# A change to a kernel

A Trainium2 kernel in Tile. Each change is traced through the code before it is run; then its result is given, and at the end why.

## The inputs

From the reference program:

~~~python
D_MODEL = 1024
BATCH = 1
SEQ = 1024
DEPTH = 1
N_HEADS = 8
N_KV_HEADS = 2
HEAD_DIM = 64
ATTN_WIDTH = N_HEADS * HEAD_DIM
KV_WIDTH = N_KV_HEADS * HEAD_DIM
WINDOW = 128
ATTN_BLOCK = 128
CONV_CH = 512
CONV_WIDTH = 31
Q_END = ATTN_WIDTH
K_END = Q_END + KV_WIDTH
V_END = K_END + KV_WIDTH
CONV_END = V_END + 2 * CONV_CH
IN_WIDTH = CONV_END + 2 * D_MODEL
N_EXPERTS = 32
TOP_K = 4
D_EXPERT = D_MODEL
SWIGLU_ALPHA = 1.702
SWIGLU_LIMIT = 7.0
MOE_BLOCK = 128
LN_EPS = 1e-5
DEEPNORM_ALPHA = (2 * DEPTH) ** 0.25
DEEPNORM_BETA = (8 * DEPTH) ** -0.25
kernel_name = "hybrid_swa_sink_conformer_moe_deepnorm"
_drawn_inputs = setup_inputs
def setup_inputs(seed: int = 0) -> dict:
    key = jax.random.key(seed)
    ks = jax.random.split(key, 24)
    def nrm(k, shape, scale):
        return jax.random.normal(k, shape, jnp.float32) * scale
    x = nrm(ks[0], (BATCH, SEQ, D_MODEL), 1.0)
    col_scale = jnp.ones((IN_WIDTH,), jnp.float32).at[K_END:V_END].set(DEEPNORM_BETA)
    w_in = nrm(ks[1], (DEPTH, D_MODEL, IN_WIDTH), D_MODEL ** -0.5) * col_scale
    b_in = nrm(ks[2], (DEPTH, IN_WIDTH), 0.02)
    attn_sinks = nrm(ks[3], (DEPTH, N_HEADS), 0.5)
    w_attn_br = nrm(ks[4], (DEPTH, ATTN_WIDTH, D_MODEL), ATTN_WIDTH ** -0.5 * DEEPNORM_BETA)
    conv_w = nrm(ks[5], (DEPTH, CONV_WIDTH, CONV_CH), CONV_WIDTH ** -0.5)
    conv_b = nrm(ks[6], (DEPTH, CONV_CH), 0.02)
    conv_ln_g = 1.0 + nrm(ks[7], (DEPTH, CONV_CH), 0.02)
    conv_ln_b = nrm(ks[8], (DEPTH, CONV_CH), 0.02)
    w_conv_br = nrm(ks[9], (DEPTH, CONV_CH, D_MODEL), CONV_CH ** -0.5 * DEEPNORM_BETA)
    b_conv_br = nrm(ks[10], (DEPTH, D_MODEL), 0.02)
    w_o = nrm(ks[11], (DEPTH, D_MODEL, D_MODEL), D_MODEL ** -0.5 * DEEPNORM_BETA)
    ln1_g = 1.0 + nrm(ks[12], (DEPTH, D_MODEL), 0.02)
    ln1_b = nrm(ks[13], (DEPTH, D_MODEL), 0.02)
    w_router = nrm(ks[14], (DEPTH, D_MODEL, N_EXPERTS), D_MODEL ** -0.5)
    b_router = nrm(ks[15], (DEPTH, N_EXPERTS), 0.01)
    w_up = nrm(ks[16], (DEPTH, N_EXPERTS, D_MODEL, 2 * D_EXPERT), D_MODEL ** -0.5)
    b_up = nrm(ks[17], (DEPTH, N_EXPERTS, 2 * D_EXPERT), 0.02)
    w_down = nrm(ks[18], (DEPTH, N_EXPERTS, D_EXPERT, D_MODEL), D_EXPERT ** -0.5 * DEEPNORM_BETA)
    b_down = nrm(ks[19], (DEPTH, N_EXPERTS, D_MODEL), 0.02)
    ln2_g = 1.0 + nrm(ks[20], (DEPTH, D_MODEL), 0.02)
    ln2_b = nrm(ks[21], (DEPTH, D_MODEL), 0.02)
    return {"x": x, "w_in": w_in, "b_in": b_in, "attn_sinks": attn_sinks, "w_attn_br": w_attn_br,
            "conv_w": conv_w, "conv_b": conv_b, "conv_ln_g": conv_ln_g, "conv_ln_b": conv_ln_b,
            "w_conv_br": w_conv_br, "b_conv_br": b_conv_br, "w_o": w_o, "ln1_g": ln1_g, "ln1_b": ln1_b,
            "w_router": w_router, "b_router": b_router, "w_up": w_up, "b_up": b_up,
            "w_down": w_down, "b_down": b_down, "ln2_g": ln2_g, "ln2_b": ln2_b}
def setup_inputs(seed=0):
    import zlib
    import numpy as np
    out = dict(_drawn_inputs(seed))
    spreads = {}
    factors = {'b_in': 5.049,
     'attn_sinks': 8.0,
     'conv_b': 5.464,
     'conv_ln_g': 7.29,
     'conv_ln_b': 8.0,
     'b_conv_br': 3.73,
     'b_router': 4.316,
     'b_up': 8.0,
     'b_down': 6.532,
     'ln2_g': 2.951,
     'ln2_b': 2.749}
    for name, (base, spread) in spreads.items():
        noise = np.random.default_rng([zlib.crc32(name.encode()), seed]).standard_normal(out[name].shape)
        drawn = base * np.exp(spread * noise) if base else spread * noise
        out[name] = jnp.asarray(drawn.astype(out[name].dtype))
    for name, factor in factors.items():
        out[name] = (out[name] * factor).astype(out[name].dtype)
    return out
~~~

## The kernel

This version passes the check below. Parts that the changes do not touch are left out, as marked.

~~~python
import math
from contextlib import ExitStack
import concourse.bass as bass
import concourse.tile as tile
from concourse import mybir
from concourse.masks import make_identity
from concourse._compat import with_exitstack
F32 = mybir.dt.float32
F32R = mybir.dt.float32r
BF16 = mybir.dt.bfloat16
I32 = mybir.dt.int32
U32 = mybir.dt.uint32
# ... lines 13 to 15 left out
PSUM = bass.MemoryType.PSUM
DRAM = bass.MemoryType.DRAM
P = 128
S = 1024
D = 1024
NB = 8
KC = 8
NE = 32
TOPK = 4
# ... lines 25 to 39 left out
NORD = 7
MID = 16
T_AT, RT, LOG, SEL = (18, 22), 2, 6, 9
TQ = 9
TA, TB, TC, TD, TE = 0, 2, 3, 7, 2
AHEAD = 6
BROW, BC, ACTB, XG = 2, 3, 3, 3
# ... lines 47 to 56 stand in the diff
                              ln1_b, w_router, b_router, w_up, b_up, w_down, b_down, ln2_g, ln2_b, out):
    nc = tc.nc
    x, w_in, b_in = x[0], w_in[0], b_in
    w_attn_br, w_conv_br, w_o = w_attn_br[0], w_conv_br[0], w_o[0]
    conv_w, w_router = conv_w[0], w_router[0]
    w_up, b_up, w_down, b_down = w_up[0], b_up[0], w_down[0], b_down[0]
    out = out[0]
    const = ctx.enter_context(tc.tile_pool(name="const", bufs=1))
    dram = ctx.enter_context(tc.tile_pool(name="dram", bufs=1, space=DRAM))
    ident = const.tile([P, P], F32, name="ident")
    make_identity(nc, ident)
    eps_t = const.tile([P, 1], F32, name="eps_t")
    nc.vector.memset(eps_t, EPS)
    hd = dram.tile([S + 3 * P, D], F32, name="hd")
    yd = dram.tile([S + 3 * P, D], F32, name="yd")
    bud = {w: dram.tile([NE, 2 * D], F32, name=f"bud{w}") for w in (P, 32)}
    xti = dram.tile([P, 2], I32, name="xti")
    tab = dram.tile([NE * TR, 2], F32, name="tab")
    def split(hi, lo, src):
        nc.scalar.activation(hi, src, AF.Copy)
        nc.vector.tensor_tensor(lo, src, hi.bitcast(F32), op=ALU.subtract)
# ... lines 78 to 81 left out
    def acc(name):
        return ps.tile([P, 512], F32, name=name, tag="acc", bufs=5)
    def trp(name):
        return ps.tile([P, 512], F32, name=name, tag="tr", bufs=3)
    class Expert:
        def __init__(self, pfx, cap, ev, idx, fast=True):
            self.pfx, self.cap, self.ev = pfx, cap, ev
            self.m, self.gi, self.si = idx
            full, rest = divmod(cap, P)
            self.full = full
            self.blocks = [(P, i * P) for i in range(full)]
            c = full * P
            for w in (64, 32):
                if rest & w:
# ... lines 96 to 101 stand in the diff
            self.xg, self.x = {}, {}
            self.act = {}
            self.aT = {}
            self.ys = {}
            self.brow = {}
        def t(self, tag, name, shape, dt=F32, bufs=2):
            return mo.tile(list(shape), dt, name=f"{self.pfx}{name}", tag=tag, bufs=bufs)
        def fetch(self, row=None):
            if row is None:
                row = self.ev(nc.gpsimd) * TR
            for i, (w, c) in enumerate(self.blocks):
                for g in range(P // w):
                    nc.gpsimd.dma_start(self.m[g * w:(g + 1) * w, i, :], tab[bass.ds(row + c, w), :])
        def indices(self):
            r = slice(0, self.nb)
            nc.vector.tensor_copy(self.gi[:, r], self.m[:, r, 0])
            for i, (w, c) in enumerate(self.blocks):
                if w < P:
                    nc.vector.tensor_scalar(self.si[:, i:i + 1], self.m[:, i, 0:1], float(P // w),
                                            (g32 if w == 32 else g64), op0=ALU.mult, op1=ALU.add)
        def gather(self, i):
            w = self.blocks[i][0]
            xg = self.xg[i] = self.t("xg", f"xg{i}", [P, D], bufs=XG)
            nc.gpsimd.indirect_dma_start(out=xg[:w, :], out_offset=None, in_=hd[:, :],
                                         in_offset=bass.IndirectOffsetOnAxis(ap=self.gi[:w, i:i + 1], axis=0))
        def x_T(self, i):
            w = self.blocks[i][0]
            if w == P and self.split:
                self.x[i] = tuple(self.t(f"x{a}{w}", f"x{a}{i}", [P, KC, w], F32R) for a in "hl")
# ... lines 131 to 133 left out
            for k0 in range(0, KC, n):
                t = trp(f"{self.pfx}xt{i}{k0}")
                for k in range(n):
                    nc.tensor.transpose(t[:, k * w:(k + 1) * w], self.xg[i][:w, (k0 + k) * P:(k0 + k + 1) * P],
                                        ident[:w, :w])
# ... lines 139 to 141 left out
                else:
                    nc.scalar.activation(self.x[i][0][:, k0:k0 + n, :], tv, AF.Copy)
        def load(self, s):
            ev = self.ev()
            self.raw[s], self.held[s] = [], []
            for h in range(2):
                raw = self.wslot(s, f"w{s}{h}")
                if s < 8:
                    v, k = s // 4, 2 * (s % 4) + h
                    src = w_up[bass.ds(ev, 1), k * P:(k + 1) * P, v * S:(v + 1) * S]
                else:
                    src = w_down[bass.ds(ev, 1), (s - 8) * 256:(s - 7) * 256, :].rearrange(
                        "e (p j) n -> p (e j) n", j=2)[:, h, :]
                nc.sync.dma_start(raw, src)
                self.raw[s].append(raw)
        def wslot(self, s, name, dt=F32):
            early = [j for j in wfree if (j in wraw) == (name[0] == "w")]
            i = early[0] if early else wfree[0]
            wfree.remove(i)
            wraw.discard(i)
            self.held[s].append(i)
            return mo.tile([P, D], dt, name=f"{self.pfx}{name}", tag=f"W{i}", bufs=1)
        def split_w(self, s, h):
            if self.split:
# ... lines 166 to 168 left out
                if not self.keep:
                    wraw.add(self.held[s][0])
                    wfree.append(self.held[s].pop(0))
                self.hi.setdefault(s, []).append(hi)
                self.lo.setdefault(s, []).append(lo)
        def load_row(self, u):
            if any(w == P for w, c in self.blocks):
                row = self.brow[u] = self.t("brow", f"br{u}", [1, 512], bufs=BROW)
                nc.gpsimd.dma_start(row, bud[P][bass.ds(self.ev(nc.gpsimd), 1), u * 512:(u + 1) * 512])
        def load_bias(self, v):
            for i, (w, c) in enumerate(self.blocks):
                if w < P:
                    ng = P // w
                    bg = self.bias[v, i] = self.t(f"bg{w}", f"bg{i}{v}", [P, 8 * w])
                    src = bud[P if w == 64 else 32][bass.ds(self.ev(nc.gpsimd), 1), v * S:(v + 1) * S].rearrange(
                        "e (g n) -> e g n", g=ng)
                    for g in range(ng):
                        nc.gpsimd.dma_start(bg[g * w:(g + 1) * w], src[:, g].to_broadcast([w, 8 * w]))
        def bias_of(self, u):
            if u in self.brow:
                bc = self.t("bc", f"bc{u}", [P, 512], bufs=BC)
                nc.gpsimd.partition_broadcast(bc, self.brow.pop(u))
                for i, (w, c) in enumerate(self.blocks):
                    if w == P:
                        self.bias[u // 2, i, u % 2] = bc
        def mm(self, s, before=None, between=None):
            if s < 8 and s % 4 == 0 or s == 8:
                self.acc = [[acc(f"{self.pfx}{'d' if s == 8 else 'u'}{s}{i}{h}") for h in range(2 if w == P else 1)]
                            for i, (w, c) in enumerate(self.blocks)]
            raw, hi, lo = self.raw.pop(s), self.hi.pop(s, None), self.lo.pop(s, None)
            order = list(range(self.nb))[::-1 if s % 2 else 1]
            for n, i in enumerate(order):
                w, c = self.blocks[i]
                if between and n and s % 2 == 0 and w < P and self.blocks[order[n - 1]][0] == P:
                    between()
                    between = None
                if before:
# ... lines 206 to 212 stand in the diff
                        terms = [(lhs[0], hi[kk]), (lhs[0], lo[kk]), (lhs[1], hi[kk])]
# ... lines 214 to 220 stand in the diff
                    else:
                        for j, (a, b) in enumerate(terms):
                            for g in range(ng):
                                if s < 8 and w == 32:
                                    rhs = b.rearrange("p (a f b t) -> p a b f t", a=2, b=2, t=2)[:, g // 2, g % 2]
                                else:
                                    rhs = b[:, g * 8 * w:(g + 1) * 8 * w]
                                nc.tensor.matmul(self.acc[i][0][g * w:(g + 1) * w, :8 * w], a[:, k, :], rhs,
                                                 start=st and j == 0, stop=sp and j == len(terms) - 1)
            wfree.extend(self.held.pop(s))
            return between
        def swiglu(self, v, i, h=0):
            w = self.blocks[i][0]
# ... lines 234 to 237 left out
            nc.vector.tensor_tensor(tt, self.acc[i][h][:, :n], self.bias[(v, i, h) if w == P else (v, i)], op=ALU.add)
            sg = self.t("sg", f"sg{v}{i}{h}", [P, n // 2])
            nc.scalar.activation(sg, tt[:, 0::2], AF.Sigmoid, scale=SWA)
# ... lines 241 to 245 left out
        def swiglus(self, v):
            for i, (w, c) in reversed(list(enumerate(self.blocks))):
                for h in range(2 if w == P else 1):
                    self.swiglu(v, i, h)
        def act_T(self, v, i):
            w = self.blocks[i][0]
            if v == 0:
                if w == P and self.split:
                    self.aT[i] = tuple(self.t(f"a{a}{w}", f"a{a}{i}", [P, KC, w], F32R) for a in "hl")
                else:
                    self.aT[i] = (self.t(f"ah{w}", f"ar{i}", [P, KC, w]),)
            t = trp(f"{self.pfx}aT{i}{v}")
            nq = w // 32
            k0 = 4 * v
            av = self.act[v, i].rearrange("p (g f j) -> p g j f", f=P, j=min(w // 32, 2))
            for q in range(nq):
                nc.tensor.transpose(t[:, q * P:(q + 1) * P], av[:, q // 2, q % 2, :] if w == P else av[:, 0, q, :],
                                    ident)
# ... lines 264 to 266 left out
            else:
                tv = t[:, :nq * P].rearrange("p (k t) -> p k t", t=w)
                dst = [a[:, k0:k0 + 4, :] for a in self.aT[i]]
            if len(dst) == 2:
                split(dst[0], dst[1], tv)
            else:
                nc.scalar.activation(dst[0], tv, AF.Copy)
        def scale_out(self, i):
            w = self.blocks[i][0]
            n = D * w // P
            ys = self.ys[i] = self.t(f"ys{w}", f"ys{i}", [P, n])
            for h, a in enumerate(self.acc[i]):
                m = min(n, 512)
                nc.scalar.activation(ys[:, h * m:(h + 1) * m], a[:, :m], AF.Copy, scale=self.m[:, i, 1:2])
        def scatter(self):
            for i, (w, c) in enumerate(self.blocks):
                ix = self.gi[:, i:i + 1]
                if w < P or i:
                    ix = self.si[:, i:i + 1]
                if w == P and i:
                    nc.gpsimd.tensor_copy(ix, self.gi[:, i:i + 1])
                s = nc.gpsimd.indirect_dma_start(out=yd.rearrange("t (c d) -> (t c) d", c=P // w),
                                                 out_offset=bass.IndirectOffsetOnAxis(ap=ix, axis=0),
                                                 in_=self.ys.pop(i), in_offset=None, compute_op=ALU.add)
                if self.full > 1 and w == P:
                    tc.declare_no_dep(s.ins, group=f"add{self.pfx}", reason="a token has one slot of an expert")
                    tc.add_to_no_dep_group(f"add{self.pfx}", s.ins)
    with ExitStack() as dctx:
        dn = dctx.enter_context(tc.tile_pool(name="dn", bufs=1))
        wctx = ExitStack()
        wp = wctx.enter_context(tc.tile_pool(name="wp", bufs=2))
        ps = dctx.enter_context(tc.tile_pool(name="ps", bufs=1, space=PSUM))
        dctx.enter_context(tc.manual_schedule())
        def slot(tag, name, dt=F32, shape=(P, S)):
            return dn.tile(list(shape), dt, name=name, tag=tag)
        def mmps(name):
            return ps.tile([P, 512], F32, name=name, tag="mm", bufs=3)
        def tmp(name, shape=(P, S)):
            return wp.tile(list(shape), F32, name=name, tag="tmp", bufs=4)
# ... lines 306 to 330 left out
        def in_cols(*cols):
            n = P // len(cols)
            return [((slice(None), slice(None), slice(i * n, (i + 1) * n)),
                     w_in[:, c0:c0 + n].rearrange("(k p) n -> p k n", p=P)) for i, c0 in enumerate(cols)]
        U = []
        xin = []
        def load_x(b):
            t = slot(f"O{b}", f"xin{b}")
            nc.sync.dma_start(t, x[b * P:(b + 1) * P, :])
            xin.append(t)
        QM = dn.tile([P, KC, S], F32, name="qkv", tag="QM")
# ... lines 342 to 356 left out
        def post_q(c):
            def post(h, sl, t):
                nc.scalar.activation(Q[c][:, sl], t, AF.Identity, bias=bq[:, c:c + 1])
            return post
        def post_k(h, sl, t):
            nc.scalar.activation(KT[:, sl], t, AF.Identity, bias=bin_c(4))
        vf = []
        def post_v(h, sl, t):
            if h == 0:
                vf.append(tmp("v"))
            nc.scalar.activation(vf[0][:, sl], t, AF.Identity, bias=bin_c(5))
        A, SG = [], {}
        def post_ug(c):
            def post(h, sl, t):
                if h == 0:
                    SG[c] = tmp(f"sg{c}")
                nc.scalar.activation(SG[c][:, sl], t, AF.Sigmoid, bias=bin_c(10 + c))
# ... lines 374 to 379 left out
        GT, M, GB = {}, [], {}
        def post_ga(c):
            def post(h, sl, t):
                if h == 0:
                    GT[c] = tmp(f"gt{c}")
                nc.scalar.activation(GT[c][:, sl], t, AF.Sigmoid, bias=bin_c(14 + c))
            return post
        def post_ya(c):
            def post(h, sl, t):
                if not M:
                    M.append(dn.tile([P, KC, S], F32, name="merged", tag="QM"))
                nc.vector.tensor_tensor(M[0][:, c, sl], t, GT[c][:, sl], op=ALU.mult)
            return post
        def post_gb(c):
            def post(h, sl, t):
                if h == 0:
                    GB[c] = slot(f"O{c}", f"gb{c}")
                nc.scalar.activation(GB[c][:, sl], t, AF.Sigmoid, bias=bin_c(22 + c))
# ... lines 398 to 406 left out
        U.append(Unit("uk", in_cols(Q_END), KC, X, post_k))
        U.append(Unit("uvv", in_cols(K_END), KC, X, post_v))
        for c in range(4):
            U.append(Unit(f"ug{c}", in_cols(V_END + 512 + c * P), KC, X, post_ug(c)))
            U.append(Unit(f"uv{c}", in_cols(V_END + c * P), KC, X, post_uv(c)))
            if c == 0:
                for q in range(4):
                    U.append(Unit(f"uq{q}", in_cols(q * 64, (q + 4) * 64), KC, X, post_q(q)))
# ... lines 415 to 420 left out
        for c in range(KC):
            U.append(Unit(f"gb{c}", in_cols(C_END + D + c * P), KC, X, post_gb(c)))
        for c in range(KC):
            U.append(Unit(f"yb{c}", [(slice(None), w_conv_br[:, cols(c)].rearrange("(c p) n -> p c n", p=P))], 4,
                          lambda: (ZH, ZL), post_yb(c)))
        def ahead(i):
            if i + 2 < len(U):
                U[i + 2].load()
            if i + 1 < len(U):
                U[i + 1].split()
        def run_unit(i, mid=None, hooks={}):
            ahead(i)
# ... lines 433 to 453 left out
        for c in range(4):
            a = slot(f"A{c}", f"a{c}", shape=(P, PAD + S))
            nc.gpsimd.memset(a[:, :PAD], 0.0)
            A.append(a)
# ... lines 458 to 465 left out
        for t in (hd, yd):
            for i in range(3):
                nc.gpsimd.dma_start(t[S + i * P:S + (i + 1) * P, :], zt)
# ... lines 469 to 471 left out
        nc.gpsimd.iota(it[:, :, 0], pattern=[[1, tq]], base=S, channel_multiplier=0,
# ... lines 473 to 476 left out
        nc.vector.tensor_copy(swap[:, 0:64], ident[:, 64:128])
        nc.vector.tensor_copy(swap[:, 64:128], ident[:, 0:64])
        def columns():
            t = ps.tile([P, 512], F32, name="pcol_ps", tag="o", bufs=1)
            nc.tensor.transpose(t[:, :50], prow, ident[:50, :50])
# ... lines 482 to 549 left out
        def scores(b, cs=(0, 2)):
            k0, W = keys(b)
# ... lines 552 to 569 left out
        def softmax(b):
            k0, W = keys(b)
# ... lines 572 to 579 left out
            for j in range(8):
                nc.scalar.activation(sc[j][:, :W], sc[j][:, :W], AF.Exp, bias=nm[:, j:j + 1],
                                     accum_out=dsum[:, j:j + 1])
            DS[b] = es, dsum
        def normalise(b):
            k0, W = keys(b)
# ... lines 586 to 741 left out
        M = M[0]
        wctx.close()
        wp = dctx.enter_context(tc.tile_pool(name="wp2", bufs=2, reuse_waits="tile"))
        rt = ctx.enter_context(tc.tile_pool(name="rt", bufs=1, side="right", reuse_waits="tile"))
        LG = []
        for i, ap in enumerate((ln1_g, ln1_b)):
            row = slot(f"C{i}", f"lrow{i}", shape=(1, D))
            nc.sync.dma_start(row, ap)
            bc = slot(f"A{i}", f"lbc{i}")
# ... lines 751 to 763 left out
        before = rt.tile([P, P], BF16, name="before")
        nc.gpsimd.memset(before, 1.0)
        nc.gpsimd.affine_select(before, before, pattern=[[1, P]], compare_op=ALU.is_gt, fill=0.0, base=0,
# ... lines 767 to 769 left out
        IDX = (rt.tile([P, NE, 4, 2], F32, name="slt"), rt.tile([P, NE, 4], I32, name="gi"),
               rt.tile([P, NE, 4], I32, name="si"))
# ... lines 772 to 776 left out
        for c in sorted(set(CAPS)):
            i, n = CAPS.index(c), CAPS.count(c)
            nc.gpsimd.memset(capr[:, i:i + n], float(c))
        id4 = wp.tile([P, NE], F32, name="id4", tag="id4", bufs=1)
        nc.gpsimd.tensor_copy(id4, ident[:, 0:NE])
        for g in range(1, P // NE):
            nc.gpsimd.tensor_tensor(id4, id4, ident[:, g * NE:(g + 1) * NE], op=ALU.add)
        ida = wp.tile([P, P], F32, name="ida", tag="ida", bufs=1)
        nc.gpsimd.tensor_scalar(ida, ident, ALPHA, None, op0=ALU.mult)
# ... lines 786 to 797 left out
        MS, ST, RG, WO, YB, DST = {}, {}, {}, {}, {}, {}
        def wo_split(b):
            MS[b] = tuple(wp.tile([P, KC, P], F32R, name=f"m{a}{b}", tag=f"w{a}") for a in "hl")
            split(MS[b][0], MS[b][1], M[:, :, b * P:(b + 1) * P])
        def wo_mm(b, h, mid={}):
# ... lines 803 to 805 left out
            for ml, W in ((MS[b][0], WH), (MS[b][0], WL), (MS[b][1], WH)):
                for k in range(KC):
                    nc.tensor.matmul(t, ml[:, k, :], W[k][:, sl], start=n == 0, stop=n == 3 * KC - 1)
# ... lines 809 to 811 left out
            if h == 0:
                ST[b] = wp.tile([P, 2, 6], F32, name=f"st{b}", tag="st")
            WO[b, h] = t
        def wo_post(b, h):
            sl = halves[h]
            nc.vector.scalar_tensor_tensor(HB[b][:, sl], HB[b][:, sl], ALPHA, WO[b, h], op0=ALU.mult, op1=ALU.add)
            nc.vector.bn_stats(ST[b][:, h, :], HB[b][:, sl])
        def ln1(b, mid=None):
            hb = HB[b]
            mv = wp.tile([P, 2], F32, name=f"mv{b}", tag="mv")
            nc.vector.bn_aggr(mv, ST[b])
            rstd = wp.tile([P, 1], F32, name=f"rstd{b}", tag="rstd")
            nc.scalar.activation(rstd, mv[:, 1:2], AF.Sqrt, bias=eps_t)
            if mid:
                mid()
            nc.vector.reciprocal(rstd, rstd)
            for sl in halves:
                nc.vector.scalar_tensor_tensor(hb[:, sl], hb[:, sl], mv[:, 0:1], LG[0][:, sl], op0=ALU.subtract, op1=ALU.mult)
# ... lines 830 to 834 left out
        def route_T(b, is_=range(2)):
# ... lines 836 to 838 left out
            for i in is_:
                t = ps.tile([P, 512], F32, name=f"hTp{b}{i}", tag="s", bufs=2)
                for k in range(4):
                    nc.tensor.transpose(t[:, k * P:(k + 1) * P], HB[b][:, (4 * i + k) * P:(4 * i + k + 1) * P], ident)
                nc.scalar.activation(hT[:, 4 * i:4 * i + 4, :], t.rearrange("p (k t) -> p k t", k=4), AF.Copy)
        def route(b):
            hT = HT.pop(b)
# ... lines 846 to 852 left out
        def select(b):
            t, part = LGP.pop(b)
# ... lines 855 to 858 left out
            ng, ex, es = sm(b, "ng", [1]), sm(b, "ex", [TOPK]), sm(b, "esum", [1])
            nc.vector.max(top, lgt)
            nc.vector.tensor_scalar(ng, top[:, 0:1], -1.0, None, op0=ALU.mult)
            nc.scalar.activation(ex, top[:, :TOPK], AF.Exp, bias=ng, accum_out=es)
# ... lines 863 to 865 left out
            nc.vector.tensor_tensor(e4, iota0[:, None, :].to_broadcast([P, TOPK, NE]),
                                    tif[:, :, None].to_broadcast([P, TOPK, NE]), op=ALU.is_equal)
            nc.vector.tensor_reduce(mk, e4.rearrange("p k e -> p e k"), axis=AX.X, op=ALU.add)
# ... lines 869 to 873 left out
            RG[b] = (e4, ex, es, tif)
        def rank(b):
            e4, ex, es, tif = RG[b]
            t = mmps(f"rkp{b}")
            nc.tensor.matmul(t[:, :NE], before, MSK[:, b, :], start=True, stop=b == 0)
            if b:
                nc.tensor.matmul(t[:, :NE], onesb, CM[:, b, :], start=False, stop=True)
            nc.vector.reciprocal(es, es)
            nc.vector.tensor_scalar(REC[:, b, :, 1], ex, es, None, op0=ALU.mult)
            e4r, rk, dst = sm(b, "e4r", [TOPK, NE]), sm(b, "rk", [TOPK]), sm(b, "dst", [TOPK], I32)
            nc.vector.tensor_tensor(e4r, e4, t[:, None, :NE].to_broadcast([P, TOPK, NE]), op=ALU.mult)
            nc.vector.tensor_reduce(rk, e4r, axis=AX.X, op=ALU.add)
            nc.vector.scalar_tensor_tensor(dst, tif, float(TR), rk, op0=ALU.mult, op1=ALU.add)
            RG[b], DST[b] = e4, dst
        def place(b):
            for k in range(TOPK):
                nc.gpsimd.tensor_scalar(REC[:, b, k, 0:1], prt, float(b * P), None, op0=ALU.add)
                i = nc.gpsimd.indirect_dma_start(out=tab[:, :], out_offset=bass.IndirectOffsetOnAxis(
                    ap=DST[b][:, k:k + 1], axis=0), in_=REC[:, b, k, :], in_offset=None)
                tc.declare_no_dep(i.ins, group="place", reason="every token has a slot of its own")
                tc.add_to_no_dep_group("place", i.ins)
        def weigh(b):
            e4 = RG[b]
            e4g, rg = sm(b, "e4g", [TOPK, NE]), sm(b, "rg", [3, NE], F32R)
            nc.vector.tensor_tensor(e4g, e4, REC[:, b, :, 1][:, :, None].to_broadcast([P, TOPK, NE]), op=ALU.mult)
            gt = sm(b, "gt", [NE])
            nc.vector.tensor_reduce(gt, e4g.rearrange("p k e -> p e k"), axis=AX.X, op=ALU.add)
            eng = nc.gpsimd if b < NB - 2 else nc.vector
            eng.tensor_copy(rg[:, 0:2, :], gt[:, None, :].to_broadcast([P, 2, NE]))
            eng.tensor_tensor(rg[:, 2, :], gt, rg[:, 0, :].bitcast(F32), op=ALU.subtract)
            RG[b] = rg
        def ranks_T(b):
            n = 3 * NE
            t = ps.tile([P, 512], F32, name=f"rgp{b}", tag="o", bufs=1)
            nc.tensor.transpose(t[:n, :P], RG[b].rearrange("p g e -> p (g e)").bitcast(F32), ident)
            nc.scalar.activation(RGT[:n, b, :], t[:n, :P], AF.Copy)
# ... lines 910 to 912 left out
        def y_init(b):
            yi = slot("O3" if b == NB - 1 else f"O{4 + b % 2}", f"yi{b}")
            for h, sl in enumerate(halves):
                nc.vector.scalar_tensor_tensor(yi[:, sl], HB[b][:, sl], ALPHA, YB[b, h], op0=ALU.mult, op1=ALU.add)
            (nc.sync if b < NB - 3 else nc.scalar).dma_start(yd[b * P:(b + 1) * P, :], yi)
        def y_ps(b, tag):
            for h, sl in enumerate(halves):
# ... lines 920 to 922 left out
        def y_out(b):
            yi = slot(f"O{4 + b % 2}", f"yi{b}")
            for h, sl in enumerate(halves):
                nc.scalar.activation(yi[:, sl], YB[b, h], AF.Copy)
            nc.scalar.dma_start(yd[b * P:(b + 1) * P, :], yi)
        small = lambda n, sh, dt=F32: rt.tile(list(sh), dt, name=n, tag=n)
# ... lines 929 to 934 left out
        def order():
# ... lines 936 to 941 left out
            nc.vector.tensor_reduce(erank, cmp, axis=AX.X, op=ALU.add)
# ... lines 943 to 947 left out
        nc.gpsimd.tensor_copy(bcol[:, 1, :], prt[:NE].to_broadcast([NE, P]))
        gated = [0]
        def expert_of(j):
            ev = {}
            def value(eng=None):
                key = gated[0], eng
                if key not in ev:
                    src = (ids, ids2)[gated[0]]
# ... lines 956 to 962 stand in the diff
            last = b == NB - 1
            if 1 <= b < NB - 2:
                wo_load(b + 2)
            wo_mm(b, 0, dict(zip(T_AT, (lambda: route_T(b - 1, (0,)), lambda: route_T(b - 1, (1,))))) if b else {})
            wo_post(b, 0)
            if b == 1:
                nc.scalar.activation(bd[:3 * NE], bdr[:3 * NE], AF.Copy)
                nc.gpsimd.tensor_tensor(bd[NE:2 * NE], bdr[NE:2 * NE], bd[NE:2 * NE].bitcast(F32), op=ALU.subtract)
            if not last:
                wo_split(b + 1)
            sel = {RT: lambda: ranks_T(b - 2) if b > 1 else None, LOG: lambda: route(b - 1), SEL: lambda: select(b - 1)} if b else {}
            if not last:
# ... lines 975 to 999 left out
        nc.scalar.activation(ids, t[0:1, 64:64 + NE], AF.Copy)
# ... lines 1001 to 1014 left out
        for e in ex[:2]:
            e.fetch()
            e.indices()
        t = ps.tile([P, 512], F32, name="ccol_ps", tag="o", bufs=1)
        ccol = small("ccol", [NE, 1])
        nc.tensor.matmul(t[:NE, 0:1], CM[:, NB, :], onesb[:, 0:1], start=True, stop=True)
        nc.vector.tensor_copy(ccol, t[:NE, 0:1])
    mctx = ExitStack()
    mo = mctx.enter_context(tc.tile_pool(name="mo", bufs=2, reuse_waits="tile"))
    ps = ctx.enter_context(tc.tile_pool(name="mps", bufs=2, space=PSUM, reuse_waits="tile"))
# ... lines 1025 to 1039 stand in the diff
                while t >= 0 and q < min(2 * t + AHEAD, 2 * total):
                    if q // 2 >= nl:
                        return free >= 2
                    e = G[q // 2][0]
                    if e.split:
                        free -= 2
                        if free < 0:
                            return False
                        free += not e.keep
                    q += 1
                if t >= 0:
                    e = G[t][0]
                    free += (6 if e.keep else 4) if e.split else 2
            return True
        def split_ahead(g, n=AHEAD):
            nonlocal nsplit
            while nsplit < min(2 * g + n, 2 * total):
                t = nsplit // 2
                G[t][0].split_w(G[t][1], nsplit % 2)
                nsplit += 1
        def load_ahead(g):
            nonlocal nloaded
            while nloaded < total and fits(g):
                G[nloaded][0].load(G[nloaded][1])
                nloaded += 1
        def overflow():
            t = trp("scnt_ps")
# ... lines 1067 to 1069 left out
            nc.vector.tensor_tensor(over, t[:, 0:NE], capr, op=ALU.subtract)
# ... lines 1071 to 1073 left out
            for m in range(1, S // P):
# ... lines 1075 to 1083 left out
            nc.vector.tensor_reduce(xcol[:, 1:2], cum2, axis=AX.X, op=ALU.add)
            nc.vector.tensor_tensor(cum, cum, nx, op=ALU.subtract)
# ... lines 1086 to 1088 left out
            nc.vector.tensor_reduce(xcol[:, 0:1], idr, axis=AX.X, op=ALU.add)
            nc.vector.tensor_tensor(cum, cum, nx, op=ALU.mult)
            nc.vector.tensor_reduce(xcol[:, 2:3], cum, axis=AX.X, op=ALU.add)
            nc.vector.scalar_tensor_tensor(xcol[:, 2:3], prt, float(P), xcol[:, 2:3], op0=ALU.mult, op1=ALU.add)
            nc.vector.scalar_tensor_tensor(xcol[:, 1:2], xcol[:, 0:1], float(TR), xcol[:, 2:3], op0=ALU.mult, op1=ALU.add)
            nc.vector.tensor_scalar(xcol[:, 1:2], xcol[:, 1:2], float(NE * TR - P), None, op0=ALU.min)
            xci = small("xci", [P, 2], I32)
# ... lines 1096 to 1126 stand in the diff
            if dve:
                st = mo.tile([P, 2, 6], F32, name=f"fst{b}", tag="fst")
                for h, sl in enumerate(HALVES):
                    nc.vector.bn_stats(st[:, h, :], y[:, sl])
                mv = mo.tile([P, 2], F32, name=f"fmv{b}", tag="fmv")
                nc.vector.bn_aggr(mv, st)
# ... lines 1133 to 1145 stand in the diff
            nc.scalar.activation(s[:, 3], s[:, 2], AF.Sqrt, bias=eps_t, scale=1.0 / D)
            nc.vector.reciprocal(s[:, 3], s[:, 3])
            for b in bs:
                y = FY.pop(b)
                nc.vector.scalar_tensor_tensor(y, y, F["s"][:, 3, b:b + 1], F["w", 1], op0=ALU.mult, op1=ALU.add)
                nc.sync.dma_start(out[b * P:(b + 1) * P, :], y)
        def fin_blocks(*bs):
            for b in bs:
                if b >= 0:
# ... lines 1155 to 1223 stand in the diff
            if not todo[g]:
                del todo[g]
            for f, a in fs:
                if of(f.__name__):
                    f(*a)
        for g in range(FIRST):
            G[g][0].load(G[g][1])
            nloaded += 1
        for e, i in blocks[:XG]:
            e.gather(i)
# ... lines 1234 to 1237 left out
        e = ex[0]
        e.x_T(0)
        split_ahead(-1)
        for g in sorted(g for g in todo if g < 0):
            behind(g)
        nc.vector.tensor_copy(bcol[:, 0, :], ccol[0:NE].to_broadcast([NE, P]))
        for g, (e, s) in enumerate(G):
            split_ahead(g)
            between = e.mm(s, (lambda i: e.x_T(i) if i else None) if g == 0 else None,
                           lambda: behind(g, lambda name: name in ("x_T", "act_T")))
            if between:
                between()
            if g == 200:
                overflow()
# ... lines 1252 to 1260 stand in the diff
        with tc.For_i(0, nxv, 1) as it:
            xe = mo.tile([1, 2], I32, name="xe", tag="xe")
            nc.sync.dma_start(xe, xti[bass.ds(it, 1), :])
            ev = {n: n.value_load(xe[0:1, 0:1], min_val=0, max_val=NE - 1) for n in (nc.sync, nc.gpsimd)}
            row = nc.gpsimd.value_load(xe[0:1, 1:2], min_val=0, max_val=NE * TR - P)
            idx = [mo.tile([P, 4, 2], F32, name="xm", tag="xm"), mo.tile([P, 4], I32, name="xgi", tag="xgi"), None]
            e = Expert("x", P, lambda eng=nc.sync: ev[eng], idx, fast=False)
            e.fetch(row)
            e.indices()
            e.gather(0)
            e.x_T(0)
            for s in range(12):
                e.load(s)
                e.mm(s)
                if s in (3, 7):
# ... lines 1276 to 1279 left out
                    e.act_T(s // 4, 0)
            e.scale_out(0)
            e.scatter()
        for b in range(NB):
            fin_load(b, f"W{b}", "ry")
# ... lines 1285 to 1287 left out
_INS = ['x', 'w_in', 'b_in', 'attn_sinks', 'w_attn_br', 'conv_w', 'conv_b', 'conv_ln_g', 'conv_ln_b', 'w_conv_br',
        'b_conv_br', 'w_o', 'ln1_g', 'ln1_b', 'w_router', 'b_router', 'w_up', 'b_up', 'w_down', 'b_down', 'ln2_g',
        'ln2_b']
_OUTS = [((1, S, D), 'float32')]
def kernel(**inputs):
# ... lines 1293 to 1299 left out
    for name in _INS:
        a = _np.ascontiguousarray(inputs[name])
        arrays[f"in_{name}_dram"] = a
        args.append(nc.dram_tensor(f"in_{name}_dram", a.shape, _mybir.dt.from_np(a.dtype), kind="ExternalInput").ap())
    for i, (shape, dtype) in enumerate(_OUTS):
        dt = _mybir.dt.from_np(_np.dtype(dtype))
        args.append(nc.dram_tensor(f"out_{i}_dram", shape, dt, kind="ExternalOutput").ap())
# ... lines 1307 to 1310 left out
~~~

## The check

Each version is built for the chip and then run in the instruction-level simulator with its race detector on. The run must end, and the outputs must be finite and agree with the reference within bounds. A version can fail by a data race, a semaphore race, a deadlock, NaN or inf, wrong values, a read of memory that it has not written, or a refusal by the build. The simulator fills memory that was never written with NaN and refuses most reads of bytes that still belong to an earlier tile. Tile gives a tile its slot at its first write; tiles of one tag take their slots in the order in which the code first writes them, while other ready work may be reordered; a deadlock over slots is found when the kernel is built.

## Change 1, to the kernel above

~~~diff
--- before.py
+++ after.py
@@ -47,10 +47,13 @@
 V_AT, S_AT = (2, 3, 4, 5, 7), (0, 3)
 CAPS = [320, 288, 256, 256, 256, 256, 192, 192, 192, 160, 160, 160, 160, 128, 128, 128,
         128, 128, 128, 96, 96, 96, 96, 96, 64, 64, 64, 64, 64, 64, 64, 64]
-PAIRS = [(6, 31), (1, 30), (13, 19), (2, 29), (9, 14), (3, 28), (10, 15), (0, 27), (21, 22), (4, 26), (8, 20), (16, 23),
-         (11, 17), (7, 24), (12, 18), (5, 25)]
+LANES = [([6, 7, 8, 9, 10, 11, 12], [13, 14, 15, 16, 17, 18, 31]),
+         ([0, 2, 1, 3, 4], [24, 19, 25, 20, 26, 21, 27, 22, 28, 23, 29, 30])]
+LAST = 5
+UNITS = {128: 12, 64: 8, 32: 5}
 TR = 9 * P
-FDVE = (0, 2, 5)
+FDVE = ()
+RING = 4
 @with_exitstack
 def kernel_body(ctx: ExitStack, tc: tile.TileContext, x, w_in, b_in, attn_sinks, w_attn_br,
                               conv_w, conv_b, conv_ln_g, conv_ln_b, w_conv_br, b_conv_br, w_o, ln1_g,
@@ -96,6 +99,7 @@
                     self.blocks.append((w, c))
                     c += w
             self.nb = len(self.blocks)
+            self.tail = False
             self.split = fast and full > 0
             self.keep = any(w < P for w, c in self.blocks)
             self.raw, self.held, self.hi, self.lo, self.bias = {}, {}, {}, {}, {}
@@ -206,7 +210,10 @@
                     before(i)
                 lhs = self.x[i] if s < 8 else self.aT[i]
                 ng = P // w
-                for kk in range(2):
+                by = [(kk, range(2)) for kk in range(2)]
+                if s == 11 and self.tail:
+                    by = [(kk, (h,)) for h in range(2) for kk in range(2)]
+                for kk, hs in by:
                     k = 2 * (s % 4) + kk if s < 8 else 2 * (s - 8) + kk
                     st, sp = k == 0, k == KC - 1
                     if w == P and self.split:
@@ -214,7 +221,7 @@
                     else:
                         terms = [(lhs[0], raw[kk])]
                     if w == P:
-                        for h in range(2):
+                        for h in hs:
                             for j, (a, b) in enumerate(terms):
                                 nc.tensor.matmul(self.acc[i][h], a[:, k, :], b[:, h * 512:(h + 1) * 512],
                                                  start=st and j == 0, stop=sp and j == len(terms) - 1)
@@ -956,7 +963,25 @@
                     ev[key] = (eng or nc.sync).value_load(src[0:1, j:j + 1], min_val=0, max_val=NE - 1)
                 return ev[key]
             return Expert(f"p{j}", CAPS[j], value, [t[:, j] for t in IDX])
-        ex = [expert_of(j) for pair in PAIRS for j in pair]
+        seq = []
+        for heavy, light in LANES:
+            hs, ls = ([(j, ph) for j in lane for ph in range(3)] for lane in (heavy, light))
+            work = lambda j: sum(UNITS[w] for w in (P,) * (CAPS[j] // P) + tuple(w for w in (64, 32) if CAPS[j] & w))
+            tot, done, n = sum(work(j) for j, ph in hs), 0, 0
+            for m, (j, ph) in enumerate(hs):
+                seq.append((j, ph))
+                done += work(j)
+                run = []
+                while n < len(ls) and not (ls[n][1] == 2 and (ls[n][0], 1) in run) and (not run or (
+                        len(ls) - n >= len(hs) - m and 2 * (n + 1) * tot <= 2 * len(ls) * done + 3 * tot)):
+                    run.append(ls[n])
+                    n += 1
+                seq += run
+            assert n == len(ls)
+        seq += [(LAST, ph) for ph in range(3)]
+        xj = {j: expert_of(j) for j, ph in seq}
+        ex = list(xj.values())
+        ex[-1].tail = True
         wo_load(2)
         wo_split(0)
         for b in range(NB):
@@ -1025,15 +1050,16 @@
     wfree, wraw = list(range(NSL)), set()
     with tc.manual_schedule():
         NS = 12
-        pairs = [(ex[n], ex[n + 1]) for n in range(0, NE, 2)]
-        G = [(e, 4 * ph + s) for pair in pairs[:-1] for ph in range(3) for e in pair for s in range(4)]
-        G += [(e, s) for e in pairs[-1] for s in range(NS)]
+        G = [(xj[j], 4 * ph + s) for j, ph in seq for s in range(4)]
         total = len(G)
         pos = {(e.pfx, s): g for g, (e, s) in enumerate(G)}
         nloaded = 0
+        kept = []
         nsplit = 0
         def fits(g):
             free, q, nl = len(wfree) - 2, nsplit, nloaded + 1
+            if g >= pos[last.pfx, 0] - 8:
+                free -= RING + 1 - len(kept)
             if free < 0:
                 return False
             for t in range(g + 1, total):
@@ -1096,31 +1122,25 @@
             nc.vector.tensor_copy(xci, xcol[:, 0:2])
             nc.sync.dma_start(xti[:, :], xci)
         last = ex[-1]
-        assert [w for w, c in last.blocks] == [64]
+        assert [w for w, c in last.blocks] == [P, P]
         FY, F = {}, {}
         HALVES = (slice(0, 512), slice(512, 1024))
-        in_halves = lambda ap: ap.rearrange("t (c d) -> (t c) d", c=2)
         def fin_const():
             for i, ap in enumerate((ln2_g, ln2_b)):
                 t = F["w", i] = mo.tile([P, D], F32, name=f"l2w{i}", tag="xg", bufs=XG)
                 nc.gpsimd.dma_start(t, ap.to_broadcast([P, D]))
-            for i, ap in enumerate((ln2_g, ln2_b)):
-                t = F["h", i] = mo.tile([P, 512], F32, name=f"l2h{i}", tag="bc", bufs=BC)
-                for h, sl in enumerate(HALVES):
-                    nc.gpsimd.dma_start(t[h * 64:(h + 1) * 64], ap[:, sl].to_broadcast([64, 512]))
-            av, df = (mo.tile([P, P], F32, name=n, tag=n, bufs=1) for n in ("f_av", "f_df"))
-            for h in range(2):
-                nc.vector.tensor_tensor(av[:, h * 64:(h + 1) * 64], ident[:, 0:64], ident[:, 64:128], op=ALU.add)
-            nc.vector.tensor_scalar(av, av, 0.5, None, op0=ALU.mult)
-            nc.vector.tensor_tensor(df, ident, av, op=ALU.subtract)
-            F["av"], F["df"] = av, df
             F["s"] = mo.tile([P, 4, NB], F32, name="f_s", tag="f_s", bufs=1)
+            while len(kept) < RING + 1:
+                kept.append(wfree.pop())
         def fin_gather():
-            F["y"] = mo.tile([P, 512], F32, name="yg", tag="ys64", bufs=2)
-            nc.gpsimd.indirect_dma_start(out=F["y"], out_offset=None, in_=in_halves(yd),
-                                         in_offset=bass.IndirectOffsetOnAxis(ap=last.si[:, 0:1], axis=0))
-        def fin_load(b, tag, pfx="fy"):
-            FY[b] = mo.tile([P, D], F32, name=f"{pfx}{b}", tag=tag, bufs=1 if tag[0] == "W" else 2)
+            for i in range(2):
+                F["y", i] = mo.tile([P, D], F32, name=f"yg{i}", tag="xh128", bufs=2)
+                nc.gpsimd.indirect_dma_start(out=F["y", i], out_offset=None, in_=yd[:, :],
+                                             in_offset=bass.IndirectOffsetOnAxis(ap=last.gi[:, i:i + 1], axis=0))
+        def fin_load(b, tag=None, pfx="fy"):
+            if tag is None:
+                tag = f"W{kept[b % RING]}"
+            FY[b] = mo.tile([P, D], F32, name=f"{pfx}{b}", tag=tag, bufs=1)
             nc.gpsimd.dma_start(FY[b], yd[b * P:(b + 1) * P, :])
         def fin_stats(b, dve=False):
             y, s = FY[b], F["s"][:, :, b:b + 1]
@@ -1133,13 +1153,10 @@
                 nc.vector.tensor_scalar(s[:, 1], mv[:, 0:1], -1.0, None, op0=ALU.mult)
                 nc.vector.tensor_scalar(s[:, 2], mv[:, 1:2], float(D), None, op0=ALU.mult)
             else:
-                for i, f in enumerate((AF.Copy, AF.Square)):
-                    o = mo.tile([P, D], F32, name=f"fo{b}{i}", tag="ys128")
-                    if i == 0:
-                        nc.scalar.activation(o, y, AF.Copy, accum_out=s[:, 0])
-                        nc.scalar.activation(s[:, 1], s[:, 0], AF.Copy, scale=-1.0 / D)
-                    else:
-                        nc.scalar.activation(o, y, AF.Square, bias=s[:, 1], accum_out=s[:, 2])
+                o = mo.tile([P, D], F32, name=f"fo{b}", tag=f"W{kept[RING]}", bufs=1)
+                nc.scalar.activation(o, y, AF.Copy, accum_out=s[:, 0])
+                nc.scalar.activation(s[:, 1], s[:, 0], AF.Copy, scale=-1.0 / D)
+                nc.scalar.activation(o, y, AF.Square, bias=s[:, 1], accum_out=s[:, 2])
             nc.vector.scalar_tensor_tensor(y, y, s[:, 1], F["w", 0], op0=ALU.add, op1=ALU.mult)
         def fin_out(*bs):
             s = F["s"][:, :, bs[0]:bs[-1] + 1]
@@ -1155,69 +1172,86 @@
                     fin_stats(b, b in FDVE)
                 else:
                     fin_out(~b)
-        def fin_slots():
-            y = F["y"]
-            nc.vector.scalar_tensor_tensor(y, last.acc[0][0], last.m[:, 0, 1:2], y, op0=ALU.mult, op1=ALU.add)
-            st = mo.tile([P, 6], F32, name="fsts", tag="fst")
-            nc.vector.bn_stats(st, y)
-            mv = mo.tile([P, 2], F32, name="fmvs", tag="fmv")
+        def fin_slots(i):
+            y = F["y", i]
+            st = mo.tile([P, 2, 6], F32, name=f"fsts{i}", tag="fst")
+            for h, sl in enumerate(HALVES):
+                nc.vector.scalar_tensor_tensor(y[:, sl], last.acc[i][h], last.m[:, i, 1:2], y[:, sl], op0=ALU.mult, op1=ALU.add)
+                nc.vector.bn_stats(st[:, h, :], y[:, sl])
+            mv = mo.tile([P, 2], F32, name=f"fmvs{i}", tag="fmv")
             nc.vector.bn_aggr(mv, st)
-            t = trp("fsp")
-            nc.tensor.matmul(t[:, 0:2], F["av"], mv, start=True, stop=True)
-            nc.tensor.matmul(t[:, 2:3], F["df"], mv[:, 0:1], start=True, stop=True)
-            s = mo.tile([P, 4], F32, name="fss", tag="fss", bufs=1)
-            nc.vector.tensor_copy(s[:, 0:3], t[:, 0:3])
-            nc.vector.scalar_tensor_tensor(s[:, 3:4], s[:, 2:3], s[:, 2:3], s[:, 1:2], op0=ALU.mult, op1=ALU.add)
-            nc.scalar.activation(s[:, 3:4], s[:, 3:4], AF.Sqrt, bias=eps_t)
-            nc.vector.scalar_tensor_tensor(y, y, s[:, 0:1], F["h", 0], op0=ALU.subtract, op1=ALU.mult)
-            nc.vector.reciprocal(s[:, 3:4], s[:, 3:4])
-            nc.vector.scalar_tensor_tensor(y, y, s[:, 3:4], F["h", 1], op0=ALU.mult, op1=ALU.add)
-        def fin_scatter():
-            nc.gpsimd.indirect_dma_start(out=in_halves(out), out_offset=bass.IndirectOffsetOnAxis(
-                ap=last.si[:, 0:1], axis=0), in_=F["y"], in_offset=None, bounds_check=2 * S - 1, oob_is_err=False)
+            s = mo.tile([P, 1], F32, name=f"fss{i}", tag="fss", bufs=2)
+            nc.scalar.activation(s, mv[:, 1:2], AF.Sqrt, bias=eps_t)
+            nc.vector.scalar_tensor_tensor(y, y, mv[:, 0:1], F["w", 0], op0=ALU.subtract, op1=ALU.mult)
+            nc.vector.reciprocal(s, s)
+            nc.vector.scalar_tensor_tensor(y, y, s, F["w", 1], op0=ALU.mult, op1=ALU.add)
+            nc.gpsimd.indirect_dma_start(out=out[:, :], out_offset=bass.IndirectOffsetOnAxis(
+                ap=last.gi[:, i:i + 1], axis=0), in_=y, in_offset=None, bounds_check=S - 1, oob_is_err=False)
         todo = {}
         rank_of = ("x_T", "swiglus", "act_T", "scale_out", "bias_of", "scatter", "fetch", "indices", "gather", "load_row",
                    "load_bias", "fin_const", "fin_gather", "fin_load", "fin_blocks")
         def at(g, f, *a):
             todo.setdefault(g, []).append((f, a))
-        blocks = [(e, i) for e in ex for i in range(e.nb)]
-        g0 = {e.pfx: pos[e.pfx, 0] for e in ex}
-        tpos = [g0[e.pfx] - (5 if n % 2 == 0 and n else 2) - e.nb + i for n, e in enumerate(ex) for i in range(e.nb)]
+        p0 = [pos[e.pfx, 0] for e in ex]
+        upto = [0]
+        for e, s in G:
+            upto.append(upto[-1] + sum(UNITS[w] for w, c in e.blocks))
+        def ahead(g, units):
+            return max((h for h in range(g) if upto[h + 1] <= upto[g] - units), default=-1)
+        heavy_of = {j for hs, ls in LANES for j in hs} | {LAST}
+        heavy = {xj[j].pfx for j in heavy_of}
+        def heavy_before(g):
+            return next(h for h in range(g - 4, -1, -4) if G[h][0].pfx in heavy)
+        tpos, before = {}, None
         for n, e in enumerate(ex):
-            p = g0[e.pfx] // 24 * 24
+            for i in range(e.nb):
+                if e.pfx in heavy:
+                    tpos[e.pfx, i] = pos[before.pfx, 11] - e.nb + i if before else i - e.nb
+                else:
+                    tpos[e.pfx, i] = heavy_before(p0[n]) + 2 - e.nb + i
+            if e.pfx in heavy:
+                before = e
+        blocks = sorted(((e, i) for e in ex for i in range(e.nb)), key=lambda ei: tpos[ei[0].pfx, ei[1]])
+        for n, e in enumerate(ex):
+            p = tpos[e.pfx, 0]
             if n > 1:
-                at(p - 21, e.fetch)
-                at(p - 17, e.indices)
+                at(max(3, ahead(p, 300)), e.fetch)
+                at(max(7, ahead(p, 230)), e.indices)
             for v in range(2):
                 q = pos[e.pfx, 4 * v]
-                at(min(q, g0[e.pfx] + 1) - 4 if e is last else q - 4, e.load_bias, v)
+                at(q - 4, e.load_bias, v)
                 at(q - 4, e.load_row, 2 * v)
                 at(q - 3, e.load_row, 2 * v + 1)
                 at(q, e.bias_of, 2 * v)
                 at(q + 1, e.bias_of, 2 * v + 1)
                 at(q + 3, e.swiglus, v)
+            q1, q2 = pos[e.pfx, 4], pos[e.pfx, 8]
             for i in range(e.nb):
-                d = -2 if n % 2 and e is not last and e.full == 0 else 0
-                at(pos[e.pfx, 4] + (d or (1 if e.nb > 1 else 0)), e.act_T, 0, i)
-                at(pos[e.pfx, 8] + (d or 0), e.act_T, 1, i)
+                if e.pfx in heavy or e.full:
+                    at(q1 + (1 if e.nb > 1 else 0), e.act_T, 0, i)
+                    at(q2 + (1 if e is last else 0), e.act_T, 1, i)
+                else:
+                    at(q1 + 2 if G[q1 - 1][0] is e else q1 - 2, e.act_T, 0, i)
+                    at(q2 - 2, e.act_T, 1, i)
                 if e is not last:
                     at(pos[e.pfx, 11], e.scale_out, i)
             if e is not last:
-                at(pos[e.pfx, 11] + (0 if e is ex[-2] else 2), e.scatter)
+                at(min(pos[e.pfx, 11] + 2, pos[last.pfx, 0] - 1), e.scatter)
         q = pos[last.pfx, 0]
-        at(q - 3, fin_const)
+        at(q - 1, fin_const)
         for b in range(NB):
-            at(q, fin_load, b, ("xh128", "xl128", "ah128", "al128")[b // 2])
-        at(q + 1, fin_gather)
-        for s, what in ((7, (0, 2)), (8, (1, ~0, ~2)), (9, (3, ~1, 5)), (10, (~3, 4, ~5, ~4)), (11, (6, 7, ~6, ~7))):
+            at(q + (0 if b < RING else 6 + b // 2), fin_load, b)
+        at(q + 8, fin_gather)
+        for s, what in ((4, (0,)), (5, (~0, 1)), (6, (~1, 2)), (8, (~2, 3)), (9, (~3, 4, 5)), (10, (~4, ~5, 6, 7)),
+                        (11, (~6, ~7))):
             at(q + s, fin_blocks, *what)
         for n, (e, i) in enumerate(blocks):
             if n >= XG:
-                f = g0[e.pfx] // 24 * 24
-                at(max(tpos[n - XG], f - 16), e.gather, i)
-        for n, (e, i) in enumerate(blocks):
+                d, o = blocks[n - XG]
+                at(max(tpos[d.pfx, o], ahead(tpos[e.pfx, i], 220)), e.gather, i)
+        for e, i in blocks:
             if e is not ex[0]:
-                at(tpos[n], e.x_T, i)
+                at(tpos[e.pfx, i], e.x_T, i)
         def behind(g, of=lambda f: True):
             fs = sorted(todo.pop(g, ()), key=lambda fa: rank_of.index(fa[0].__name__))
             todo[g] = [fa for fa in fs if not of(fa[0].__name__)]
@@ -1252,9 +1286,10 @@
             load_ahead(g)
             behind(g)
         assert not todo
-        fin_slots()
-        fin_scatter()
-        last.scale_out(0)
+        for i in (1, 0):
+            fin_slots(i)
+        for i in range(2):
+            last.scale_out(i)
     nxv = nc.values_load(nxi[0:1, 0:1], min_val=0, max_val=NPX)
     with tc.If(nxv > 0):
         last.scatter()
~~~

### Trace

1. Hunks in order.
 - `PAIRS` becomes `LANES`, `LAST`, `UNITS`. `FDVE` becomes empty. `RING = 4`.
 - `self.tail` is added. In `mm`, s == 11 of the last expert runs half by half over `acc[i][h]`.
 - `seq`, `xj`, `ex` replace the pair list, and `G` comes from `seq`.
 - `fits` reserves `RING + 1 - len(kept)` W slots near the end, and `fin_const` pops them.
 - `fin_gather` uses tag "xh128"; `fin_load` and `fo` use tags `W{kept[..]}`.
 - `fin_slots(i)` handles 128-row blocks and scatters to `out`.
 - Schedule positions `tpos`, `fetch`, `indices`, `gather`, `x_T` are recomputed with `ahead` and `heavy_before`, and those of `act_T` with `heavy`.
 - The tail calls `fin_slots` for 1, 0, then two `scale_out`s.

2. Does the `seq` loop place every light phase (`assert n == len(ls)`)? Lane 0 has 21 heavy and 21 light phases. At m=0, n=1, `20 >= 21` is false, so there is one light phase per heavy phase, and n ends at 21. Lane 1 has work 32, 24, 29, 24, 24 per phase, so tot = 399, with 36 light phases. At m=0, done=32: n goes 0, 1, and phase 2 of p24 is blocked by `(ls[n][0], 1) in run`, giving n=2. At m=7, done=226, the bound is 21 but phase 2 is blocked at n=20. At m=12 n=32; m=13 gives 35; m=14 takes item 35, giving 36. The assertion holds. `total` = 384 and the last expert (5, cap 256, blocks [P, P]) starts at q = 372.

3. `mm` with `tail`: `by` is (0,h0),(1,h0),(0... for h=0 then the same for h=1. `k` for s=11 is 6, 7; `st` is false for both and `sp` is true at k=7 for each half. Each half has its own `acc` tile, so each group closes once. This closes.

4. Are the last expert's activations ready? `swiglus(0)` is at q+3, `act_T(0)` at q1+1 = q+5, `swiglus(1)` at q+7 and `act_T(1)` at q+9. `mm` s=8 and 9 read k=0..3, written by v=0. s=10 reads k=4, after `behind(q+9)`. Closed.

5. The ring of `FY`. Blocks 0..3 load at q, blocks 4 and 5 at q+8, 6 and 7 at q+9. `FY[3]` leaves in `fin_blocks(~3, 4, 5)` at q+9, ranked after `fin_load`, so the load of 7 into `W{kept[3]}` is written before the code of its slot's last readers. Does anything those readers need sit behind it on GpSimd? `fin_out(3)` uses ScalarE, VectorE and the sync queue. By g = q+9, `min(2*g + 6, 2*total)` equals 2*total, so every split is already issued. No cycle over engines is shown; how the builder treats that inversion under `manual_schedule` is not printed.

6. `fin_gather` puts two 4096-byte tiles in "xh128" at q+8. The last reader of the x tiles is `mm` s=7 at q+7. Indices in `gi` at or above S fall into the spare rows of `yd`, which has S + 3*P rows, and `bounds_check=S - 1` drops them on `out`. Its operands are SBUF and DRAM, legal for GpSimd DMA. NSL is left out, so the W slot total cannot be formed.

7. Now the schedule of index fetches. Who writes `gi` for each expert before its `gather`? Only `e.fetch` then `e.indices` (`nc.vector.tensor_copy(self.gi[:, r], self.m[:, r, 0])`). `for e in ex[:2]` does this early for p6 and p13. The others get `at(max(3, ahead(p, 300)), e.fetch)` and `at(max(7, ahead(p, 230)), e.indices)`.

8. First trips by hand. `seq` starts (6,0),(13,0),(6,1),(13,1),(6,2),(13,2),(7,0),(14,0). CAPS[6] = 192 gives 12 + 8 = 20 units per step; CAPS[13] = 128 gives 12. So `upto` is: [1]=20, [2]=40, [3]=60, [4]=80, [8]=128, [12]=208, [16]=256, [17]=276, [18]=296. `pos["p6", 11]` = 19. p7 has nb = 2 (cap 192), so `tpos` is 17 and 18. p6 has -2 and -1; p13 has `heavy_before(4) + 2 - 1` = 1.

9. p7's fetch: 276 - 300 is negative, so `ahead` is -1 and the fetch falls at g = 3. Indices: 276 - 230 = 46, largest h with upto[h+1] <= 46 is 1, so the floor places it at g = 7.

10. p7's gather: sorted `blocks` is (p6,0),(p6,1),(p13,0),(p7,0),(p7,1),... With XG = 3, n = 3 takes d = p6, o = 0, tpos -2. `ahead(17, 220)`: 276 - 220 = 56, upto[2] = 40 fits and upto[3] = 60 does not, so h = 1. The call is `at(max(-2, 1), e.gather, 0)`, at g = 1. For n = 4: 296 - 220 = 76, upto[3] = 60 fits, upto[4] = 80 does not, so g = 2. Both precede fetch (3) and indices (7). No floor of 7 stands in the gather line. `rank_of` sorts only within one g, so it cannot restore the order.

11. Was it so before? The old p for the second pair is 24: fetch 3, indices 7, gather `f - 16` = 8. The old order was sound, and the floors 3 and 7 are its remnants. A later case in the new code: p14 has tpos 25, upto[25] = 404. Fetch is at 5, indices at `ahead` of 174, h = 9, and gather at `ahead` of 184, h = 9, with `indices` ranked first. Only p7's two blocks are caught.

12. What does the early gather read? `in_offset=...ap=self.gi[:w, i:i + 1]` on p7's part of the `gi` tile. That tile is one allocation over all experts; the printed writers are per expert, and p7's has not run. Dependencies follow code order, so the later `indices` becomes a write after this read and does not feed it. The lines after the IDX allocation are left out; if one cleared `gi`, the gather would fetch wrong rows instead. No printed line fills it.

13. Weighing: the ring inversion and W slot count are possible only. The gather at g = 1 before the fetch at g = 3 is certain on every schedule and met near the start of the expert phase. The forecast is a read of unwritten index memory by p7's first gather, with wrong rows as the lesser alternative.

Verdict before the run: it reads memory that it has not written, or goes out of bounds (chance of passing: 4 in 100).

### Result

The version deadlocked.

~~~text
DeadlockException: Deadlock detected!
Tile xys0_18637 (needed by I-18414, BassTileLoopBlock from kernel.py::1296) is waiting for a slot of tag 'ys128' of pool 'mo' (bufs=2); all of that tag's slots are held by p5ys0_18385, p5ys1_18388.
If the tiles on a line above must be live at the same time, raise bufs= for their tag or give some of them another tag.
  line 1342, in kernel: with _tile.TileContext(nc) as tc:
~~~

## Trying a fix

The loop's `xys0` needs a slot of `ys128`, whose two slots `p5ys0` and `p5ys1` hold. `LAST = 5` gives the last expert two 128-row blocks, so `last.scale_out` fills both slots before the `If`; `last.scatter()` reads them inside it, and they evidently stay held into the loop. Formerly the single block used `ys64`. A repair can give both another home. `xl128` has two 4096-byte slots, free after step 7, and the unsplit loop expert likely never uses it. Scaling inside the `If` would instead hold four of five `acc` slots. A similar clash follows: `fo` takes `W{kept[RING]}` while the reload uses W0 to W7, so that slot is skipped. Separately, step 10's gather of p7 precedes its indices and gets the floor 7.

~~~diff
--- before.py
+++ after.py
@@ -282,5 +282,5 @@
             w = self.blocks[i][0]
             n = D * w // P
-            ys = self.ys[i] = self.t(f"ys{w}", f"ys{i}", [P, n])
+            ys = self.ys[i] = self.t("xl128" if self.tail else f"ys{w}", f"ys{i}", [P, n])
             for h, a in enumerate(self.acc[i]):
                 m = min(n, 512)
@@ -1249,5 +1249,5 @@
             if n >= XG:
                 d, o = blocks[n - XG]
-                at(max(tpos[d.pfx, o], ahead(tpos[e.pfx, i], 220)), e.gather, i)
+                at(max(7, tpos[d.pfx, o], ahead(tpos[e.pfx, i], 220)), e.gather, i)
         for e, i in blocks:
             if e is not ex[0]:
@@ -1317,5 +1317,5 @@
             e.scatter()
         for b in range(NB):
-            fin_load(b, f"W{b}", "ry")
+            fin_load(b, f"W{[i for i in range(NSL) if i != kept[RING]][b]}", "ry")
             fin_stats(b, True)
             fin_out(b)
~~~

The loop gets a free `ys128` slot, and the two long-lived tiles reuse existing bytes. At g = 7 `indices` ranks before `gather`, and p7's first transpose waits until 17. The reload needs at least nine W slots, which the split lookahead makes likely. The left-out lines of `x_T` and of the final reload are the main risk, with a race in the new tail behind them; a pass is more likely than not. Chance of passing: 72 in 100.

The patched version passed the check.

The build got past the slots and the check passed. With "xl128" for the last expert the reported fault is cured. The floor, a separate edit, moves p7's gathers from g = 1 and 2 to g = 7. No run tested a hunk alone, and the patched version was not run on a chip.

"A similar clash follows" is unproven: every printed use of an `fo` tile lies before the `If`, and the reload calls `fin_stats(b, True)`, which makes none. That the patch finds its nine W slots was a guess before the run; the build bears it out, since the list must have eight entries besides `kept[RING]`. That "xl128" is not needed by the loop's expert rested on the left-out lines of `x_T`.

## Why change 1 failed

The rule is that a tag's live tiles may not exceed its `bufs`. The likely reason the holders stay live is that an `If` is scheduled as one unit, so tiles made outside it and read inside it are freed only after it, and the loop stands inside that same `If`; the message shows the holders, not this. Before the change the last expert's `[64]` block kept "ys128" clear.

A second rule concerns p7: an index must be written before the gather that reads it in code order, because dependencies follow that order.

On a chip. The build stops while the instructions are being ordered, so no program exists and nothing reaches a chip.

The trace in hindsight. No step visited the tag of the closing `scale_out` calls. Step 1 lists "two `scale_out`s", and step 6 treats "xh128" only. The question left out was which tag two P-row blocks take and who asks for it next. `f"ys{w}"`, the default `bufs=2`, the `scatter` inside the `If` and the loop's `scale_out(0)` of a 128-row expert are all printed.

Steps 8 to 10 recount correctly: p7's gathers fall at g = 1 and 2, its indices at 7. That is a second fault, which the patched version removes with a floor of 7, where `indices` ranks before `gather`. Its outcome was never run. Step 11 holds as well: `ahead` does not fall as the position grows, so the later gathers come no earlier than p14's 9.

Step 13 erred in letting this fault decide the forecast, since a deadlock over slots stops the build before anything executes. Step 5's ring order stands unchanged in the patched version, which passed.

To carry over. When a change alters which object is handled last, work out its tile tags from its new shapes. Count its tiles that stay live into a following `If` or loop against `bufs`, together with what that block takes from the same tag.
